# A change to a kernel

A Trainium2 kernel in Tile. Each change is traced through the code before it is run; then its result is given, and at the end why.

## The inputs

From the reference program:

~~~python
D_MODEL = 1024
BATCH = 1
SEQ = 1024
DEPTH = 2
DEC_BATCH = 1
DEC_SEQ = 64
PAST_LEN = 128
CHUNK = 64
N_A = DEPTH // 2
N_B = DEPTH - N_A
RMS_EPS = 1e-5
RW_HEAD = 64
RW_HEADS = D_MODEL // RW_HEAD
D_DECAY_LORA = 64
D_AAA_LORA = 64
D_GATE_LORA = 160
LNX_EPS = 64e-5
HEAD_DIM = 64
N_Q_HEADS = D_MODEL // HEAD_DIM
N_KV_HEADS = 4
GROUP = N_Q_HEADS // N_KV_HEADS
WINDOW = 128
WIN_CHUNKS = WINDOW // CHUNK
ROT_DIM = HEAD_DIM // 4
ROPE_THETA = 500000.0
ATTN_SCALE = 1.0 / math.sqrt(HEAD_DIM)
NEG_INF = -1e30
D_FF = ((8 * D_MODEL // 3 + 255) // 256) * 256
kernel_name = "yoco_rwkv7_swa_sink_stream_step"
_drawn_inputs = setup_inputs
def setup_inputs(seed: int = 0) -> dict:
    key = jax.random.key(seed)
    ks = iter(jax.random.split(key, 48))
    nrm = lambda shape, scale: jax.random.normal(next(ks), shape, jnp.float32) * scale
    gain = lambda shape: 1.0 + nrm(shape, 0.02)
    D = D_MODEL
    KVW = N_KV_HEADS * HEAD_DIM
    QW = N_Q_HEADS * HEAD_DIM
    return {
        "x_prompt": nrm((BATCH, SEQ, D), 1.0),
        "x_sample": nrm((DEC_BATCH, DEC_SEQ, D), 1.0),
        "state_wkv": nrm((N_A, DEC_BATCH, RW_HEADS, RW_HEAD, RW_HEAD), 0.5),
        "state_shift": nrm((N_A, DEC_BATCH, D), 1.0),
        "cache_k": nrm((DEC_BATCH, WINDOW, N_KV_HEADS, HEAD_DIM), 1.0),
        "cache_v": nrm((DEC_BATCH, WINDOW, N_KV_HEADS, HEAD_DIM), 1.0),
        "norm_mix": gain((DEPTH, D)),
        "norm_ffn": gain((DEPTH, D)),
        "rw_mu": jax.random.uniform(next(ks), (N_A, 6, D), jnp.float32),
        "rw_w_rkv": nrm((N_A, 3, D, D), D ** -0.5),
        "rw_w0": -1.5 + nrm((N_A, D), 1.0),
        "rw_w1": nrm((N_A, D, D_DECAY_LORA), D ** -0.5),
        "rw_w2": nrm((N_A, D_DECAY_LORA, D), 0.1 * D_DECAY_LORA ** -0.5),
        "rw_a0": nrm((N_A, D), 0.1),
        "rw_a1": nrm((N_A, D, D_AAA_LORA), D ** -0.5),
        "rw_a2": nrm((N_A, D_AAA_LORA, D), 0.5 * D_AAA_LORA ** -0.5),
        "rw_g1": nrm((N_A, D, D_GATE_LORA), D ** -0.5),
        "rw_g2": nrm((N_A, D_GATE_LORA, D), D_GATE_LORA ** -0.5),
        "rw_k_k": 0.85 + nrm((N_A, D), 0.02),
        "rw_k_a": gain((N_A, D)),
        "rw_r_k": nrm((N_A, RW_HEADS, RW_HEAD), 0.1),
        "rw_lnx_w": gain((N_A, D)),
        "rw_lnx_b": nrm((N_A, D), 0.02),
        "rw_w_o": nrm((N_A, D, D), D ** -0.5),
        "kv_norm": gain((D,)),
        "w_kv": nrm((D, 2 * KVW), D ** -0.5),
        "b_kv": nrm((2 * KVW,), 0.02),
        "w_q": nrm((N_B, D, QW), D ** -0.5),
        "b_q": nrm((N_B, QW), 0.02),
        "attn_sinks": nrm((N_B, N_KV_HEADS, GROUP), 1.0),
        "w_o": nrm((N_B, QW, D), QW ** -0.5),
        "b_o": nrm((N_B, D), 0.02),
        "ffn_w_in": nrm((DEPTH, D, 2 * D_FF), D ** -0.5),
        "ffn_w_out": nrm((DEPTH, D_FF, D), D_FF ** -0.5),
        "norm_final": gain((D,)),
    }
def setup_inputs(seed=0):
    import zlib
    import numpy as np
    out = dict(_drawn_inputs(seed))
    spreads = {}
    factors = {'norm_ffn': 2.966,
     'rw_w1': 6.173,
     'rw_w2': 5.738,
     'rw_k_k': 30.844,
     'rw_lnx_w': 4.653,
     'rw_lnx_b': 4.156,
     'kv_norm': 8.184,
     'b_kv': 8.128,
     'b_q': 8.0,
     'attn_sinks': 64.0,
     'b_o': 16.154,
     'norm_final': 23.221}
    for name, (base, spread) in spreads.items():
        noise = np.random.default_rng([zlib.crc32(name.encode()), seed]).standard_normal(out[name].shape)
        drawn = base * np.exp(spread * noise) if base else spread * noise
        out[name] = __import__('jax').numpy.asarray(drawn.astype(out[name].dtype))
    for name, factor in factors.items():
        out[name] = (out[name] * factor).astype(out[name].dtype)
    return out
~~~

## The kernel

This version passes the check below. Parts that the changes do not touch are left out, as marked.

~~~python
import math
from collections import deque, namedtuple
from contextlib import ExitStack
import concourse.bass as bass
import concourse.tile as tile
from concourse import mybir
from concourse._compat import with_exitstack
F32 = mybir.dt.float32
F32R = mybir.dt.float32r
AF = mybir.ActivationFunctionType
ALU = mybir.AluOpType
AX = mybir.AxisListType
PSUM = bass.MemoryType.PSUM
DRAM = bass.MemoryType.DRAM
EM05 = math.exp(-0.5)
LNX_EPS = 64e-5
def bc(ap, n):
    return ap.unsqueeze(len(ap.shape)).broadcast_to(list(ap.shape) + [n])
def mid(ap, n):
    return ap.unsqueeze(1).broadcast_to([ap.shape[0], n] + list(ap.shape[1:]))
class Two:
    def __init__(self, tc):
        self.tc, self.pe = tc, 0
    def at(self, pe, rest):
        self.pe, self.tc.cur_priority = int(pe * 1000000), int(rest * 1000000)
    def __enter__(self):
        self.rest, self.tc.cur_priority = self.tc.cur_priority, self.pe
    def __exit__(self, *a):
        self.pe, self.tc.cur_priority = self.tc.cur_priority, self.rest
        return False
class Rwkv:
    def __init__(self, tc, sb, ps, cst, scr):
        self.tc, self.nc, self.sb, self.ps, self.c, self.scr = tc, tc.nc, sb, ps, cst, scr
        self.n = 0
        self.two = Two(tc)
    def t(self, shape, tag, bufs=1, dt=F32):
        self.n += 1
        return self.sb.tile(shape, dt, name=f"r_{tag}_{self.n}", tag=tag, bufs=bufs)
    def p(self, shape, tag, bufs):
        self.n += 1
        return self.ps.tile(shape, F32, name=f"p_{tag}_{self.n}", tag=tag, bufs=bufs)
    def pp(self):
        return self.p([128, 512], "rp", 2)
    def pc(self):
        return self.p([128, 512], "rc", 2)
    def mm(self, *a, **k):
        with self.two:
            self.nc.tensor.matmul(*a, **k)
    def tr(self, *a):
        with self.two:
            self.nc.tensor.transpose(*a)
    def tmp(self, n=64):
        return self.t([128, 8, 65], "rt", 3)[:, :, :n]
    def start(self):
        nc = self.nc
        self.W = self.sb.tile([128, 8, 64], F32, name="W", tag="W", bufs=1)
        nc.gpsimd.memset(self.W, 0.0)
    def prep(self, ch):
        nc, c = self.nc, self.c
        V, S, G = nc.vector, nc.scalar, nc.gpsimd
        r = self.t([128, 8, 64], "r_r")
        k = self.t([128, 8, 64], "r_k")
        a = self.t([128, 8, 64], "r_a")
        s = self.t([128, 8, 64], "r_s", 2)
        flat = lambda x: x.rearrange("p a b -> p (a b)")
        for x, n in ((s, "s"), (k, "k"), (a, "a"), (r, "r")):
            nc.sync.dma_start(flat(x), self.scr[n][ch])
        kkr, sq = self.tmp(), self.tmp()
        G.tensor_tensor(out=kkr, in0=k, in1=bc(c["k_k"], 64), op=ALU.mult)
        S.activation(sq, kkr, AF.Square)
        pn = self.pp()[0:64, 0:16].rearrange("p (par j) -> p par j", par=2)
        for j in range(8):
            self.mm(pn[:, :, j], lhsT=sq[:, j, :], rhs=c["bd"][:, 0:128:64], start=True, stop=True)
        n4 = self.t([128, 32], "n4")
        for q in range(4):
# ... lines 76 to 81 left out
        IP, P = s, self.tmp(65)
# ... lines 83 to 85 left out
        S.activation(IP, s, AF.Exp, scale=-1.0)
        PC = self.t([128, 8], "PC", 3)
        V.tensor_copy(PC, P[:, :, 63])
        AR = self.t([128, 8, 2, 64], "AR", 3)
        BK = self.t([128, 8, 2, 64], "BK")
        V.tensor_tensor(out=AR[:, :, 1, :], in0=r, in1=P, op=ALU.mult)
        kp = self.t([128, 8, 64], "rkr")
        V.scalar_tensor_tensor(out=kp, in0=a, scalar=-1.0, in1=bc(c["k_a"], 64), op0=ALU.add, op1=ALU.mult)
        V.scalar_tensor_tensor(out=kp, in0=kp, scalar=1.0, in1=k, op0=ALU.add, op1=ALU.mult)
        V.tensor_tensor(out=BK[:, :, 1, :], in0=kp, in1=IP, op=ALU.mult)
        V.tensor_tensor(out=a, in0=a, in1=kkr, op=ALU.mult)
        V.tensor_tensor(out=BK[:, :, 0, :], in0=a, in1=IP, op=ALU.mult)
        V.scalar_tensor_tensor(out=AR[:, :, 0, :], in0=kkr, scalar=-1.0, in1=Pex, op0=ALU.mult, op1=ALU.mult)
        G.tensor_tensor(out=kp, in0=kp, in1=r, op=ALU.mult)
        G.tensor_tensor(out=kp, in0=kp, in1=bc(c["r_k"], 64), op=ALU.mult)
        X = self.t([128, 16, 128], "G", 2)
        flat2 = lambda x: x.rearrange("p a b -> p (a b)")
        for g in range(2):
            ps = [self.pp().rearrange("p (a b) -> p a b", a=4) for _ in range(2)]
            for i in range(4):
                for par in range(2):
                    h = slice(64 * par, 64 * par + 64)
                    self.mm(ps[par][:, i, :], lhsT=flat2(BK[h, 4 * g + i]), rhs=flat2(AR[h, 4 * g + i]), start=True, stop=True)
            for par in range(2):
                V.tensor_tensor(out=X[:, 8 * par + 4 * g:8 * par + 4 * g + 4, :], in0=ps[par], in1=mid(c["mask"], 4), op=ALU.mult)
        vf = self.t([128, 8, 64], "vf", 3)
        nc.sync.dma_start(flat(vf), self.scr["v"][ch])
        pb = self.pp()
        self.mm(pb, lhsT=c["bd"], rhs=flat(kp), start=True, stop=True)
        V.tensor_tensor(out=flat(vf), in0=pb, in1=flat(vf), op=ALU.mult)
        return dict(AR=AR, BK=BK, X=X, PC=PC, vf=vf, nl=nl)
    def prep2(self, d):
        nc = self.nc
        V, S = nc.vector, nc.scalar
        AR, X = d["AR"], d["X"]
        d["W"] = self.inverse(X, d["nl"])
        Xh = X.rearrange("p (par j) t -> p j par t", par=2)
        V.tensor_copy(Xh[0:64, :, 0, 0:64], AR[0:64, :, 0, :])
        S.copy(Xh[0:64, :, 1, 0:64], AR[64:128, :, 0, :])
        flat2 = lambda x: x.rearrange("p a b -> p (a b)")
        BT = d["BT"] = self.t([128, 16, 64], "BT")
        ps = [self.pp().rearrange("p (a b) -> p a b", a=8) for _ in range(2)]
        for i in range(8):
            for par in range(2):
                h = slice(64 * par, 64 * par + 64)
                self.tr(ps[par][:, i, :], flat2(d["BK"][h, i]), self.c["id"][h, h])
        for par in range(2):
            S.copy(BT[:, 8 * par:8 * par + 8, :], ps[par])
    def inverse(self, X, nl):
        nc, c = self.nc, self.c
        V, S, G = nc.vector, nc.scalar, nc.gpsimd
        W = self.W
        Xh = X.rearrange("p (par j) t -> p j par t", par=2)
        st = self.t([128, 1024], "f4", 2)
        for q in range(4):
            d = 32 * (q % 2)
            src = Xh[d:d + 32, :, q // 2, d:d + 32].rearrange("p j t -> p t j").unsqueeze(2).broadcast_to([32, 32, 4, 8])
            S.copy(st[32 * q:32 * q + 32].rearrange("p (t g j) -> p t g j", g=4, j=8), src)
        N12 = self.t([128, 8, 32], "in12")
        S.copy(N12[0:32], Xh[0:32, :, 0, 32:64])
        S.copy(N12[64:96], Xh[0:32, :, 1, 32:64])
        NL = self.t([128, 1024], "f4", 2)
        V.transpose(out=NL, in_=st)
        NL = NL.rearrange("p (a b) -> p a b", a=32)
        V.tensor_tensor(out=NL, in0=NL, in1=mid(nl, 32), op=ALU.mult)
        one = NL.rearrange("p a b -> p (a b)")[:, 32:1024:66]
        ev = NL.rearrange("p (a two) b -> p a two b", two=2)
        Z = self.t([128, 1024], "f4", 2).rearrange("p (h c r b) -> p h c r b", h=2, c=4, r=4)
        tm = Z.rearrange("p h c r b -> p (h c r b)")[:, 0:512].rearrange("p (a b) -> p a b", b=32)
# ... lines 155 to 170 left out
        XL = Z[:, :, 0]
        q4 = lambda x: x.rearrange("p h r (q f) -> p h (r q) f", f=4)[:, :, :, 0:2]
        V.tensor_copy(q4(XL), q4(Z[:, :, 3]))
        xe = XL.rearrange("p h r (a two) -> p h r a two", two=2)
# ... lines 175 to 178 left out
        XD, WD, QT = D3[:, 0], D3[:, 1], D3[:, 2]
        for h in range(2):
            XO = Z[:, h, 1].rearrange("p a b -> p (a b)")
            V.transpose(out=XO, in_=XL[:, h].rearrange("p a b -> p (a b)"))
        for h in range(2):
            XO = Z[:, h, 1].rearrange("p a b -> p (a b)").rearrange("p (r g j) -> p j r g", r=4, g=4)
# ... lines 185 to 190 left out
        ps = self.pc()[:, 0:256].rearrange("p (a b) -> p a b", a=8)
        for j in range(8):
            for lo in (0, 64):
                self.mm(ps[lo + 32:lo + 64, j, :], lhsT=N12[lo:lo + 32, j, :], rhs=XD[lo:lo + 32, j, :],
                                 start=True, stop=True)
        S.copy(QT[32:64], ps[32:64])
        V.tensor_copy(QT[96:128], ps[96:128])
        ps = self.pc()[:, 0:256].rearrange("p (a b) -> p a b", a=8)
        for j in range(8):
            for lo in (32, 96):
                self.mm(ps[lo - 32:lo, j, :], lhsT=QT[lo:lo + 32, j, :], rhs=WD[lo:lo + 32, j, :],
                                 start=True, stop=True)
        S.copy(W[0:32, :, 32:64], ps[0:32])
        V.tensor_copy(W[64:96, :, 32:64], ps[64:96])
        return W
    def chain(self, ch, d, M):
        nc = self.nc
        V, S, G = nc.vector, nc.scalar, nc.gpsimd
        sv = self.t([128, 16, 64], "sv")
        nc.sync.dma_start(sv[64:128].rearrange("p a b -> p (a b)"), self.scr["vt"][ch * 64:ch * 64 + 64, :])
        svh = sv.rearrange("p (j par) v -> p j par v", par=2)
        V.tensor_copy(svh[0:64, :, 0, :], M[0:64])
        S.copy(svh[0:64, :, 1, :], M[64:128])
        E = lambda x: x.rearrange("p (a b) -> p a b", a=8)
        Y, U0p = E(self.p([128, 512], "ry", 1)), E(self.pc())
        X, BT, W = d["X"], d["BT"], d["W"]
        heads = [(i, i // 2, slice(64 * (i % 2), 64 * (i % 2) + 64)) for i in range(16)]
        for i, j, h in heads:
            self.mm(U0p[h, j, :], lhsT=X[:, 8 * (i % 2) + j, 0:64], rhs=sv[:, i, :], start=True, stop=True)
        for i, j, h in heads:
            self.mm(Y[h, j, :], lhsT=d["AR"][h, j, 1, :], rhs=M[h, j, :], start=j == 0, stop=False)
        U0 = self.t([128, 8, 64], "yc")
        S.copy(U0, U0p)
        Up = E(self.pc())
        for i, j, h in heads:
            self.mm(Up[h, j, :], lhsT=W[h, j, :], rhs=U0[h, j, :], start=True, stop=True)
        V.tensor_copy(svh[0:64, :, 0, :], Up[0:64])
        S.copy(svh[0:64, :, 1, :], Up[64:128])
        Sp = E(self.pc())
        for i, j, h in heads:
            self.mm(Sp[h, j, :], lhsT=BT[:, 8 * (i % 2) + j, :], rhs=sv[:, i, :], start=True, stop=True)
        for i, j, h in heads:
            self.mm(Y[h, j, :], lhsT=X[:, 8 * (i % 2) + j, 64:128], rhs=sv[:, i, :], start=False, stop=j == 7)
        Mn = self.t([128, 8, 64], "M", 2)
        V.tensor_tensor(out=Mn, in0=Sp, in1=M, op=ALU.add)
        V.tensor_tensor(out=Mn, in0=Mn, in1=bc(d["PC"], 64), op=ALU.mult)
        return Mn, Y
    def post(self, ch, d, Y):
        nc, c = self.nc, self.c
        V, S, G = nc.vector, nc.scalar, nc.gpsimd
        flat = lambda x: x.rearrange("p a b -> p (a b)")
        vf, g = d["vf"], self.t([128, 8, 64], "g")
        nc.sync.dma_start(flat(g), self.scr["g"][ch])
        G.tensor_tensor(out=vf, in0=vf, in1=bc(c["lnx_b"], 64), op=ALU.add)
        G.tensor_tensor(out=vf, in0=vf, in1=g, op=ALU.mult)
        G.tensor_tensor(out=g, in0=g, in1=bc(c["lnx_w"], 64), op=ALU.mult)
        sm = self.t([128, 4, 8], "sm", 2)
        V.tensor_reduce(out=sm[:, 0, :], in_=Y, axis=AX.X, op=ALU.add)
        V.tensor_scalar(out=sm[:, 0, :], in0=sm[:, 0, :], scalar1=-1.0 / 64, scalar2=None, op0=ALU.mult)
        yc = self.t([128, 8, 64], "yc")
        V.tensor_tensor(out=yc, in0=Y, in1=bc(sm[:, 0, :], 64), op=ALU.add)
        S.activation(Y, yc, AF.Square)
        V.tensor_reduce(out=sm[:, 1, :], in_=Y, axis=AX.X, op=ALU.add)
        V.tensor_scalar(out=sm[:, 2, :], in0=sm[:, 1, :], scalar1=1.0 / 64, scalar2=LNX_EPS, op0=ALU.mult, op1=ALU.add)
        G.tensor_tensor(out=sm[:, 3, :], in0=sm[:, 2, :], in1=c["power"], op=ALU.pow)
        G.tensor_tensor(out=yc, in0=yc, in1=bc(sm[:, 3, :], 64), op=ALU.mult)
        for j in range(8):
            self.tr(Y[0:64, j, :], yc[0:64, j, :], c["id"][0:64, 0:64])
            self.mm(Y[64:128, j, :], lhsT=yc[64:128, j, :], rhs=c["id"][64:128, 64:128], start=True, stop=True)
        V.tensor_tensor(out=g, in0=Y, in1=g, op=ALU.mult)
        V.tensor_tensor(out=vf, in0=g, in1=vf, op=ALU.add)
        nc.sync.dma_start(self.scr["z"][ch], flat(vf))
LOW = (2.5, 4.5)
D, T_P, T_S, NCH = 1024, 1024, 64, 17
NF = 22
RMS_EPS = 1e-5
TA, TB, TBJ = 512, 576, 580
SOFF = 516
SCALE = 0.125
VEC = ("norm_mix0 norm_mix1 norm_ffn0 norm_ffn1 kv_norm norm_final mu0 mu1 mu2 mu3 mu4 mu5 "
       "a0 k_k k_a r_k lnx_w lnx_b b_q b_o shift b_kv sinks").split()
RING, EXTRA, EARLY = 11, 4, 13
Pair = namedtuple("Pair", "tag hi lo")
class Dense:
    def __init__(self, tc, sb, ps, c):
        self.tc, self.nc, self.sb, self.ps, self.c = tc, tc.nc, sb, ps, c
        self.n = self.turn = 0
        self.more = self.esb = None
        self.mixed = []
        self.spare, self.early = deque("x" * RING), deque()
    def t(self, shape, tag, bufs, dt=F32, sb=None):
        self.n += 1
        return (sb or self.sb).tile(shape, dt, name=f"{tag}_{self.n}", tag=tag, bufs=bufs)
    def st(self, w=584):
        return self.t([128, w], "st", 4)
    def tmp(self):
        return self.t([128, 580], "es", 4, sb=self.esb) if self.esb else self.st()
    def hx(self):
        return self.t([128, 584], "hx", 8)
    def bank(self):
        self.n += 1
        return self.ps.tile([128, 512], F32, name=f"dp_{self.n}", tag="dp", bufs=3)
    def raw(self):
        return self.t([128, 512], "wr", 3)
    def weight(self, src, rows=128, raw=None):
        return [self.piece(src[:, o:min(o + 512, src.shape[1])], rows, raw) for o in range(0, src.shape[1], 512)]
    def piece(self, src, rows=128, raw=None):
        nc = self.nc
        n = src.shape[1]
        hi, lo = self.t([128, 512], "wh", 6, F32R), self.t([128, 512], "wl", 6, F32R)
        self.turn += 1
        x, h, l = (raw or self.raw)()[:rows, :n], hi[:rows, :n], lo[:rows, :n]
        nc.sync.dma_start(x, src)
        nc.scalar.copy(h, x)
        (nc.gpsimd if self.turn % 3 == 0 else nc.vector).tensor_tensor(out=l, in0=x, in1=h, op=ALU.subtract)
        return h, l
    @staticmethod
    def part(w, o, n):
        h, l = w[o // 512]
        o %= 512
        return h[:, o:o + n], l[:, o:o + n]
    def pair(self, late=False):
        t = (self.early if self.early and not (late and self.spare) else self.spare).popleft()
        pool, bufs = {"x": (self.sb, RING), "m": (self.more, EXTRA), "e": (self.esb, EARLY)}[t]
        return Pair(t, *[self.t([128, 580], t + n, bufs, F32R, pool) for n in "hl"])
    def free(self, *pairs):
        for p in pairs:
            if p.tag != "e":
                self.spare.append(p.tag)
            elif self.esb:
                self.early.append(p.tag)
    def split(self, x, rows=128, eng=None, late=False):
        T = x.shape[1] if len(x.shape) == 2 else x.shape[1] * x.shape[2]
        p = self.pair(late)
        hi, lo = p.hi[:rows, :T], p.lo[:rows, :T]
        if len(x.shape) == 3:
            hi, lo = (y.rearrange("p (c t) -> p c t", t=64) for y in (hi, lo))
        self.nc.scalar.copy(hi, x)
        (eng or self.nc.vector).tensor_tensor(out=lo, in0=x, in1=hi, op=ALU.subtract)
        return p
    def mm(self, ps, parts):
        last = len(parts) - 1
        for i, (wh, wl, xh, xl) in enumerate(parts):
            self.nc.tensor.matmul(ps, lhsT=wh, rhs=xh, start=i == 0, stop=False)
            self.nc.tensor.matmul(ps, lhsT=wh, rhs=xl, start=False, stop=False)
            self.nc.tensor.matmul(ps, lhsT=wl, rhs=xh, start=False, stop=i == last)
    def full(self, src, xs, groups, evac):
        w = self.weight(src)
        for off, n in groups:
            ps = self.bank()[:, :n]
            self.mm(ps, [(*self.part(w, k * 128, 128), x.hi[:, off:off + n], x.lo[:, off:off + n]) for k, x in enumerate(xs)])
            evac(off, n, ps)
    def first(self, ws, xs, groups, evac):
        (off, n), = groups
        ps = [self.bank()[:, :n] for _ in ws]
        for k, x in enumerate(xs):
            for w, p in zip(ws, ps):
                (wh, wl), xh, xl = self.part(w, k * 128, 128), x.hi[:, off:off + n], x.lo[:, off:off + n]
                self.nc.tensor.matmul(p, lhsT=wh, rhs=xh, start=k == 0, stop=False)
                self.nc.tensor.matmul(p, lhsT=wl, rhs=xh, start=False, stop=False)
                self.nc.tensor.matmul(p, lhsT=wh, rhs=xl, start=False, stop=k == 7)
        for j, p in enumerate(ps):
            evac(j, off, n, p)
    def low(self, src, M, tag):
        nc, w = self.nc, self.t([128, 8, 2, M], tag, 1, F32R, self.esb)
        n = min(8, 512 // M)
        for k in range(0, 8, n):
            x, q = self.raw()[:, :n * M], slice(k, k + n)
            nc.sync.dma_start(x, src[:, k * M:k * M + n * M])
            x = x.rearrange("p (k m) -> p k m", m=M)
            nc.scalar.copy(w[:, q, 0, :], x)
            nc.vector.tensor_tensor(out=w[:, q, 1, :], in0=x, in1=w[:, q, 0, :], op=ALU.subtract)
        return w
    def low_banks(self, tag, groups):
        self.n += len(groups)
        return [self.ps.tile([128, 512], F32, name=f"lp_{self.n}_{i}", tag=tag, bufs=2) for i in range(len(groups))]
    def low_step(self, ps, w, k, x, groups):
        M = w.shape[3]
        wk = w[:, k].rearrange("p s m -> p (s m)")
        parts = [(0, 2 * M, x.hi), (0, M, x.lo)] if M <= 64 else [(0, M, x.hi), (M, 2 * M, x.hi), (0, M, x.lo)]
        if k == 7:
            parts.reverse()
        for (o, n), p in zip(groups, ps):
            for i, (a, b, y) in enumerate(parts):
                self.nc.tensor.matmul(p[:b - a, :n], lhsT=wk[:, a:b], rhs=y[:, o:o + n],
                                      start=k == 0 and i == 0, stop=k == 7 and i == len(parts) - 1)
    def low_sum(self, p, M, n):
        t = (self.t([128, 290], "ls", 2, sb=self.esb) if n <= 290 else self.tmp())[:M, :n]
        self.nc.scalar.copy(t, p[M:2 * M, :n])
        self.nc.vector.tensor_tensor(out=t, in0=p[:M, :n], in1=t, op=ALU.add)
        return t
    def behind(self, i, before):
        info = mybir.DependencyInfo(mybir.DependencyClass.Sync, mybir.DependencyReason.DATA)
        self.tc.add_manual_dep(i.ins, before.ins.name, info, reason="order")
    def stack(self, t, x, q):
        n = x.shape[0]
        self.nc.scalar.copy(t[:n, q], x)
        self.nc.vector.tensor_tensor(out=t[n:2 * n, q], in0=x, in1=t[:n, q], op=ALU.subtract)
class Norm:
    def __init__(self, dn, T, fast=False):
        self.dn, self.T, self.fast, self.k = dn, T, fast, 0
        self.blocks = [(b, o, min(128, T - o)) for b, o in enumerate(range(0, T, 128))]
    def add(self, x):
        dn, T, nc, k = self.dn, self.T, self.dn.nc, self.k
        self.k += 1
        if k == 0:
            self.acc = dn.t([128, 584], "lo", 2)
            nc.vector.tensor_tensor(out=self.acc[:, :T], in0=x, in1=x, op=ALU.mult)
            return
        sq = dn.tmp()
        nc.scalar.activation(sq[:, :T], x, AF.Square)
        e = nc.vector if self.fast or k in (2, 4, 6, 7) else nc.gpsimd
        e.tensor_tensor(out=self.acc[:, :T], in0=self.acc[:, :T], in1=sq[:, :T], op=ALU.add)
    def finish(self):
        dn, T, nc, c = self.dn, self.T, self.dn.nc, self.dn.c
        rn = dn.t([128, 8], "rn", 2)
        ps = dn.bank()
        for b, o, n in self.blocks:
            nc.tensor.matmul(ps[:n, b:b + 1], lhsT=self.acc[:, o:o + n], rhs=c["ones"][:, 0:1], start=True, stop=True)
        out = self.rs = dn.t([128, 584], "rstd", 1)
        full = T // 128
        for r, q in ((128, slice(0, full)), (T % 128, slice(full, full + 1))):
            if r and q.stop > q.start:
                nc.scalar.activation(rn[:r, q], ps[:r, q], AF.Sqrt, scale=1.0 / D, bias=c["eps_r"][:r])
                nc.vector.reciprocal(out=rn[:r, q], in_=rn[:r, q])
        dgs = dn.t([128, 584], "lo", 2)
        f, r = 128 * full, T % 128
        nc.vector.tensor_tensor(out=dgs[:, :f].rearrange("p (b q) -> p b q", q=128), in0=mid(c["id"], full), in1=bc(rn[:, 0:full], 128), op=ALU.mult)
        if r:
            nc.vector.tensor_scalar(out=dgs[:r, f:T], in0=c["id"][:r, :r], scalar1=rn[:r, full:full + 1], scalar2=None, op0=ALU.mult)
        yield
        for g, w, n in ((0, f, 128), (f, r, r)):
            if w:
                p = dn.bank()
                nc.tensor.matmul(p[:, :w], lhsT=c["ones"][:n, :], rhs=dgs[:n, g:g + w], start=True, stop=True)
                nc.scalar.copy(out[:, g:g + w], p[:, :w])
def go(job, *sides):
    for _ in job:
        for s in sides:
            next(s, None)
    for s in sides:
        for _ in s:
            pass
def several(n, gen):
    while True:
        for _ in range(n):
            if next(gen, gen) is gen:
                return
        yield
@with_exitstack
def tile_stream_step(ctx: ExitStack, tc: tile.TileContext, I, O):
    nc = tc.nc
    V, S, G = nc.vector, nc.scalar, nc.gpsimd
    cp = ctx.enter_context(tc.tile_pool(name="const", bufs=1))
    sb = ctx.enter_context(tc.tile_pool(name="dense", bufs=1))
    ps = ctx.enter_context(tc.tile_pool(name="psum", bufs=1, space=PSUM))
    dp = ctx.enter_context(tc.tile_pool(name="scratch", bufs=1, space=DRAM))
# ... lines 448 to 451 left out
    def load(half):
        hs = []
        for j in range(8):
            h = dn.hx()
            nc.sync.dma_start(h[:, 1:513], xin[half][:, j, :512])
            if half == "B":
                nc.sync.dma_start(h[:, SOFF + 1:SOFF + 65], xin[half][:, j, 512:576])
                G.memset(h[:, 513:SOFF + 1], 0.0)
            hs.append(h)
        return hs
    def const(n):
        c[n] = cp.tile(list(I[n].shape), F32, name="c_" + n, tag=n)
        nc.sync.dma_start(c[n], I[n])
    for n, w, x in (("eps_r", 1, RMS_EPS), ("power", 8, -0.5)):
        c[n] = cp.tile([128, w], F32, name=n, tag=n)
        G.memset(c[n], x)
    S.activation(cp.tile([128, 1], F32, name="warm", tag="warm"), c["eps_r"], AF.Sqrt)
    hA = load("A")
    const("id")
    vecs = cp.tile([128, 8 * len(VEC)], F32, name="vecs", tag="vecs")
    nc.sync.dma_start(vecs, I["vecs"])
    vec = {n: vecs[:, 8 * i:8 * i + 8] for i, n in enumerate(VEC)}
    c.update({n: vec[n] for n in ("k_k", "k_a", "r_k", "lnx_w", "lnx_b")})
    c["ones"] = cp.tile([128, 128], F32, name="ones", tag="ones")
    G.memset(c["ones"], 1.0)
    mu1 = cp.tile([128, 48], F32, name="mu1", tag="mu1")
    i0 = 8 * VEC.index("mu0")
    V.tensor_scalar(out=mu1, in0=vecs[:, i0:i0 + 48], scalar1=-1.0, scalar2=1.0, op0=ALU.mult, op1=ALU.add)
    scr = {n: dp.tile([NCH, 128, 512], F32, name="s_" + n, tag="s_" + n) for n in ("r", "k", "a", "g", "v", "z", "s")}
    scr["vt"] = dp.tile([NCH * 64, D], F32, name="s_vt", tag="s_vt")
    hlast = cp.tile([128, 8], F32, name="hlast", tag="hlast")
    shout = cp.tile([128, 2, 8], F32, name="shout", tag="shout")
    def put(name, half, j, stg):
        c0 = halves[half][2]
        dst = scr[name][c0:c0 + 8, :, j * 64:j * 64 + 64].rearrange("c p t -> p c t")
        nc.sync.dma_start(dst, stg[:, 0:512].rearrange("p (c t) -> p c t", t=64))
        if half == "B":
            nc.sync.dma_start(scr[name][16, :, j * 64:j * 64 + 64], stg[:, SOFF:SOFF + 64])
    def inputs(half, hs):
# ... lines 491 to 493 left out
        T = TA if half == "A" else TBJ
# ... lines 495 to 506 left out
        for j, h in enumerate(hs):
            if j in pool:
                G.tensor_tensor(out=h[:, 1:T + 1], in0=h[:, 1:T + 1], in1=rs[:, :T], op=ALU.mult)
            else:
                i = V.scalar_tensor_tensor(out=h[:, 1:T + 1], in0=h[:, 1:T + 1], scalar=vec["norm_mix0"][:, j:j + 1], in1=rs[:, :T],
                                           op0=ALU.mult, op1=ALU.mult)
                if half == "A" and j:
                    dn.behind(i, dn.mixed[j - 1])
            if half == "A":
# ... lines 516 to 526 left out
    def mix(hs, m, T, xs, late):
        for j, h in enumerate(hs):
            x = dn.tmp()[:, :T]
            S.activation(x, h[:, 1:T + 1], AF.Identity, scale=mu1[:, 8 * m + j:8 * m + j + 1])
            dn.mixed.append(V.scalar_tensor_tensor(out=x, in0=h[:, 0:T], scalar=vec[f"mu{m}"][:, j:j + 1], in1=x, op0=ALU.mult, op1=ALU.add))
            xs.append(dn.split(x, eng=G if j % (2 if T == TA else 4) else V, late=late))
            yield
    copy_out = {"A": V.tensor_copy, "B": S.copy}
    mixed = {"A": (TA, [(0, 512)]), "B": (TBJ, [(0, 290), (290, 290)])}
    def streamed(hs, half, name, step):
        for k, _ in enumerate(mixes(half, hs, name)):
            yield
            step(k, xs[half + name][k])
            dn.free(xs[half + name][k])
    def decay(half, hs):
        T, groups = mixed[half]
        c0 = halves[half][2]
        ps = dn.low_banks("rp", groups)
        yield from streamed(hs, half, "w", lambda k, x: dn.low_step(ps, low["w1"], k, x, groups))
        y = dn.pair(late=half == "B")
        for (o, n), p in zip(groups, ps):
            x, q = dn.low_sum(p, 64, n), slice(o, o + n)
            S.activation(x, x, AF.Tanh)
            dn.stack(y.hi, x, q)
# ... lines 551 to 553 left out
        def summed(hh, ch, n, sg):
            acc, out = dn.bank(), dn.st()
            for j in range(4):
                nc.tensor.matmul(acc[:, j * n:j * n + n], lhsT=sg[:n, j * 128:j * 128 + 128], rhs=c["tri"][:n, :n], start=True, stop=True)
            copy_out[half](out[:, :4 * n].rearrange("p (c j t) -> p c j t", j=4, t=64), acc[:, :4 * n].rearrange("p (j c t) -> p c j t", j=4, t=64))
            nc.sync.dma_start(scr["s"][ch:ch + n // 64, :, hh * 256:hh * 256 + 256].rearrange("c p f -> p c f"),
                              out[:, :4 * n].rearrange("p (c f) -> p c f", f=256))
# ... lines 561 to 564 left out
        for hh in range(2):
# ... lines 566 to 573 left out
            for b, (o, ch, n) in enumerate(blocks):
                p, sg = dn.bank(), dn.st()
                nc.tensor.matmul(p[:n, :], lhsT=y.hi[:, o:o + n], rhs=wa, start=True, stop=False)
                nc.tensor.matmul(p[:n, :], lhsT=y.lo[:97, o:o + n], rhs=wb[:97], start=False, stop=True)
                S.activation(sg[:n, :512], p[:n, :], AF.Sigmoid)
                if old:
# ... lines 580 to 585 left out
    def rate(half, hs, two):
        T, groups = mixed[half]
        ps = dn.low_banks("rc", groups)
        yield from streamed(hs, half, "a", lambda k, x: dn.low_step(ps, low["a1"], k, x, groups))
        two.append(dn.pair(late=half == "B"))
        y = two[0].hi
        for (o, n), p in zip(groups, ps):
            dn.stack(y, dn.low_sum(p, 64, n), slice(o, o + n))
        yield
        for j in range(8):
            if j % 2 == 0:
# ... lines 597 to 600 left out
                V.tensor_tensor(out=wb[:64], in0=x, in1=wa[:64], op=ALU.subtract)
            stg, m = dn.st(), slice(j % 2 * 128, j % 2 * 128 + 128)
            for o, n in groups:
                p = dn.bank()[:, :n]
                nc.tensor.matmul(p, lhsT=wa[:, m], rhs=y[:, o:o + n], start=True, stop=False)
                nc.tensor.matmul(p, lhsT=wb[:64, m], rhs=y[:64, o:o + n], start=False, stop=True)
                S.activation(stg[:, o:o + n], p, AF.Sigmoid, bias=vec["a0"][:, j:j + 1])
            put("a", half, j, stg)
            yield
    def gate(half, hs, two):
        T, groups = mixed[half]
        pa, pb = (dn.low_banks(t, groups) for t in ("rp", "rc"))
        def step(k, x):
            dn.low_step(pa, low["g1a"], k, x, groups)
            dn.low_step(pb, low["g1b"], k, x, groups)
        yield from streamed(hs, half, "g", step)
        sga, gb = dn.t([128, 584], "lo", 2), two[0].lo
        for (o, n), a, b in zip(groups, pa, pb):
            S.activation(sga[:, o:o + n], a[:, :n], AF.Sigmoid)
            x = dn.low_sum(b, 32, n)
            S.activation(x, x, AF.Sigmoid)
            dn.stack(gb, x, slice(o, o + n))
            S.copy(gb[64:96, o:o + n], x)
        ga = dn.split(sga[:, :T], late=half == "B")
        yield
        for j in range(8):
            if j % 2 == 0:
                x, wa, wb = dn.raw(), *(dn.t([128, 512], t, 6, F32R) for t in ("wh", "wl"))
                a, b = slice(0, 256), slice(256, 512)
                nc.sync.dma_start(x[:, a], I["g2a"][:, j * 128:j * 128 + 256])
                nc.sync.dma_start(x[:32, b], I["g2b"][:, j * 128:j * 128 + 256])
# ... lines 632 to 637 left out
            for o, n in groups:
                p, q = dn.bank()[:, :n], slice(o, o + n)
                nc.tensor.matmul(p, lhsT=wa[:96, 256 + m:256 + m + 128], rhs=gb[:96, q], start=True, stop=False)
                nc.tensor.matmul(p, lhsT=wa[:, m:m + 128], rhs=ga.hi[:, q], start=False, stop=False)
                nc.tensor.matmul(p, lhsT=wa[:, m:m + 128], rhs=ga.lo[:, q], start=False, stop=False)
# ... lines 643 to 653 left out
                nc.tensor.transpose(p[:, b * 128:b * 128 + 128], stg[:, b * 128:b * 128 + 128], c["id"])
# ... lines 655 to 660 left out
                nc.tensor.transpose(p[:64, :128], stg[:, SOFF:SOFF + 64], c["id"])
# ... lines 662 to 685 left out
    def all(gen):
        for _ in gen:
            pass
    def take(n, gen):
        for _ in range(n):
            next(gen, None)
            yield
    def both(*gens):
        while [g for g in gens if next(g, g) is not g]:
            yield
    def held(gen):
        for _ in range(8):
            while not dn.spare:
                yield
            next(gen)
            yield
    def wait(n):
        for _ in range(n):
            yield
    def chain(*gens):
        for g in gens:
            yield from g
    def mixed_in(half, get, xs, res):
        T, groups, c0 = halves[half]
        for j in range(8):
            x = get()[:, :T]
            nc.sync.dma_start(x.rearrange("p (c t) -> p c t", t=64),
                              scr["z"][c0:c0 + T // 64, :, j * 64:j * 64 + 64].rearrange("c p t -> p c t"))
            xs.append(dn.split(x))
            nc.sync.dma_start(x, xin[half][:, j, :])
            res.append(x)
            yield
    def mix_out(half, xs, norm):
        T, groups, c0 = halves[half]
        for j, x in enumerate(norm.x):
            dn.full(I["rwo"][j], xs, groups,
                    lambda o, n, p: V.tensor_tensor(out=x[:, o:o + n], in0=p, in1=x[:, o:o + n], op=ALU.add))
            norm.add(x)
            if j == 7:
                dn.free(*xs)
            yield
    def fresh(half, x, fast=False):
        n = Norm(dn, halves[half][0], fast)
        n.x, n.rs = x, None
        return n
    def normed(norm, gain, xs):
        T = norm.T
        if norm.rs is None:
            yield from norm.finish()
            yield
        for j in range(8):
            x = dn.st()[:, :T]
            V.scalar_tensor_tensor(out=x, in0=norm.x[j][:, :T], scalar=vec[gain][:, j:j + 1], in1=norm.rs[:, :T],
                                   op0=ALU.mult, op1=ALU.mult)
            xs.append(dn.split(x, eng=G if j % 2 else V))
            yield
    class Ffn:
        def __init__(self, half, l, x, xs, keep=1):
            self.l, self.x, self.xs, self.keep, self.acts = l, x, xs, keep, {}
            self.T, self.groups, _ = halves[half]
# ... lines 746 to 782 left out
        def main(self):
            for f in range(NF):
                self.up(f)
                if f % 2 == 0 and 0 < f <= NF - 2 * self.keep:
                    all(self.down(f - 2))
                yield
        def rest(self, norm):
            def add(m, _):
                norm.add(self.x[m][:, :self.T])
            for f in range(NF - 2 * self.keep, NF, 2):
                yield from self.down(f, after=add if f == NF - 2 else None)
    def final(half, norm, x, o=0):
        yield from norm.finish()
        rs = norm.rs
        yield
        n = norm.T
        for j in range(8):
            y = x[j][:, o:o + n]
            V.scalar_tensor_tensor(out=y, in0=y, scalar=vec["norm_final"][:, j:j + 1], in1=rs[:, :n], op0=ALU.mult, op1=ALU.mult)
            nc.sync.dma_start(O["y" + half][:, j, o:o + n], y)
            yield
    def prio(p):
        tc.cur_priority = int(p * 1000000)
    prio(0)
    ectx = ExitStack()
    dn.esb = ectx.enter_context(tc.tile_pool(name="early", bufs=1, side="right"))
# ... lines 809 to 811 left out
    first = inputs("A", hA)
# ... lines 813 to 818 left out
    two = {"A": [], "B": []}
# ... lines 820 to 833 left out
    rsb = rctx.enter_context(tc.tile_pool(name="rwkv", bufs=1, side="right"))
# ... lines 835 to 837 left out
    M = rw.t([128, 8, 64], "M", 2)
    G.memset(M, 0.0)
    def recur(chunks, M, base, low):
# ... lines 841 to 843 left out
        for i, ch in enumerate(chunks):
# ... lines 845 to 849 left out
            M, Y = rw.chain(ch, d, M)
# ... lines 851 to 857 left out
    M = recur(range(8), M, 1, LOW[0])
# ... lines 859 to 867 left out
    M = recur(range(8, 16), M, 3, LOW[1])
    nc.sync.dma_start(O["wkv_p"], M.rearrange("p a b -> p (a b)"))
    M = rw.t([128, 8, 64], "M", 2)
    nc.sync.dma_start(M.rearrange("p a b -> p (a b)"), I["s0"])
    M = recur([16], M, 3.5, LOW[1] + 0.4)
# ... lines 873 to 879 left out
    F = Ffn("A", 0, xA, x0)
    all(F.main())
    rctx.close()
    asb = ctx.enter_context(tc.tile_pool(name="attn", bufs=1, side="right"))
    A = Attention(tc, asb, ps, c, dn, vec, I, O)
    dn.more = asb
# ... lines 886 to 903 left out
    F = Ffn("B", 0, xB, x0)
# ... lines 905 to 921 left out
    F = Ffn("A", 1, xA, x0, keep=2)
# ... lines 923 to 931 left out
    F = Ffn("B", 1, xB, x0)
# ... lines 933 to 939 left out
class Attention:
    def __init__(self, tc, sb, ps, c, dn, vec, I, O):
        self.tc, self.nc, self.sb, self.ps, self.c, self.dn, self.vec, self.I, self.O = tc, tc.nc, sb, ps, c, dn, vec, I, O
        nc = self.nc
        t = lambda shape, n: sb.tile(shape, F32, name=n, tag=n, bufs=1)
        self.kT, self.kS = t([128, 2, T_P], "kT"), t([128, 2, 192], "kS")
        self.v, self.vC, self.vS = t([128, 8, 256], "vtok"), t([128, 256], "vC"), t([64, 256], "vS")
        self.swapped = t([128, 576], "swapped")
        nc.gpsimd.memset(self.swapped, 0.0)
        nc.sync.dma_start(self.kS[:, :, 0:128], I["ck"])
        nc.sync.dma_start(self.vC, I["cv"])
        self.n = 0
    def t(self, shape, tag, bufs):
        self.n += 1
        return self.sb.tile(shape, F32, name=f"a_{tag}_{self.n}", tag=tag, bufs=bufs)
    def rope(self, x, dst, T, groups, cs):
        nc, t = self.nc, self.swapped
        for a in (0, 64):
            nc.sync.dma_start(t[a:a + 8, :T], x[a + 8:a + 16, :T])
            nc.sync.dma_start(t[a + 8:a + 16, :T], x[a:a + 8, :T])
        nc.vector.tensor_tensor(out=t[:, :T], in0=t[:, :T], in1=cs[:, 1, :T], op=ALU.mult)
        for o, n, to in dst:
            a, b, y = cs[:, 0, o:o + n], t[:, o:o + n], x[:, o:o + n]
            if len(to.shape) == 3:
                a, b, y = (z.rearrange("p (c t) -> p c t", t=64) for z in (a, b, y))
            nc.gpsimd.tensor_tensor(out=to, in0=y, in1=a, op=ALU.mult)
            nc.vector.tensor_tensor(out=to, in0=to, in1=b, op=ALU.add)
    def angles(self, half, T):
        cs = self.t([128, 2, 576], "cs", 1)
        self.nc.sync.dma_start(cs[:, :, :T], self.I["cs" + half])
        return cs
    def keys(self, half, xs, hv, cs):
        nc, dn, I, O = self.nc, self.dn, self.I, self.O
# ... lines 973 to 983 left out
                nc.tensor.transpose(p[:, b * 128:b * 128 + 128], stg[:, b * 128:b * 128 + 128], self.c["id"])
# ... lines 985 to 987 left out
                nc.tensor.transpose(p[:64, :128], stg[:, 512:576], self.c["id"])
# ... lines 989 to 1010 left out
    def queries(self, half, xs, hv, cs):
        T, groups, _ = hv
        q = self.q = self.t([128, 9, 8, 64], "q", 1)
        yield from self.late(self.I["wq"], 8, xs, groups, "b_q",
                             lambda j, stg: self.rope(stg, [(0, T, q[:, :T // 64, j, :])], T, groups, cs))
    def attend(self, half):
        for i in range(8 if half == "A" else 9):
            self.chunk(half, i, self.q)
    def chunk(self, half, i, q):
        nc, dn, c = self.nc, self.dn, self.c
        V, S, G = nc.vector, nc.scalar, nc.gpsimd
# ... lines 1022 to 1031 left out
        for m in range(2):
            sc = []
            mx = self.t([128, 6, 4], "mx", 2)
            for par in range(2):
                self.n += 1
                p = self.ps.tile([128, 512], F32, name=f"sc_{self.n}", tag="rc", bufs=2)[:, :2 * nk].rearrange("p (a k) -> p a k", a=2)
# ... lines 1038 to 1049 left out
            P = []
# ... lines 1051 to 1061 left out
            po = self.ps.tile([128, 512], F32, name=f"po_{self.n}", tag="ry", bufs=1)[:, :256]
            for par in range(2):
# ... lines 1064 to 1068 left out
                pt = self.ps.tile([128, 512], F32, name=f"pt_{self.n}", tag="rp", bufs=2).rearrange("p (s g q) -> p s g q", s=2, g=2)
# ... lines 1070 to 1072 left out
                        nc.tensor.transpose(pt[0:n, si, g, :], e[:, g, at:at + n], c["id"])
# ... lines 1074 to 1080 left out
    def outputs(self, hv, xs):
        T, q = hv[0], self.q
        for j in range(8):
            xs.append(self.dn.split(q[:, :T // 64, j, :]))
            yield
    def out(self, xs, x, hv, norm):
        nc, dn, I = self.nc, self.dn, self.I
        T, groups, _ = hv
        for j in range(8):
            dn.full(I["wo"][j], xs, groups,
                    lambda o_, n, p: nc.vector.scalar_tensor_tensor(
                        out=x[j][:, o_:o_ + n], in0=p, scalar=self.vec["b_o"][:, j:j + 1], in1=x[j][:, o_:o_ + n],
                        op0=ALU.add, op1=ALU.add))
            norm.add(x[j][:, :T])
            if j == 7:
                dn.free(*xs)
            yield
# ... lines 1098 to 1102 left out
    tiles = lambda w: w.reshape(8, 128, -1, 128).transpose(2, 1, 0, 3).reshape(-1, 128, 1024)
# ... lines 1104 to 1138 left out
def _constants():
# ... lines 1140 to 1144 left out
    mask = np.tile(np.concatenate([exc, inc], 1), (2, 1))
# ... lines 1146 to 1150 left out
    def cs(pos):
        ang = pos.astype(f32)[:, None] * inv[None, :]
        out = np.zeros((128, 2, len(pos)), f32)
        out[:, 0] = 1
        for b in (0, 8, 64, 72):
            out[b:b + 8, 0], out[b:b + 8, 1] = np.cos(ang).T, np.sin(ang).T * (1 if b % 64 else -1)
        return out
# ... lines 1158 to 1160 left out
_OUT = {"yA": (128, 8, 512), "yB": (128, 8, 576), "wkv_p": (128, 512), "wkv_s": (128, 512), "shift_p": (128, 8), "shift_s": (128, 8),
        "k_p": (128, 2, 128), "k_s": (128, 2, 128), "v_p": (128, 256), "v_s": (128, 256)}
def _unlay(o):
    import numpy as np
    tok = lambda x: x.transpose(2, 1, 0).reshape(-1, D)
    yA, yB = tok(o["yA"]), tok(o["yB"])
    wkv = lambda x: x.reshape(2, 64, 8, 64).transpose(2, 0, 3, 1).reshape(1, 1, 16, 64, 64)
    key = lambda x: x.transpose(2, 1, 0).reshape(1, 128, 4, 64)
    val = lambda x: x.reshape(1, 128, 4, 64)
    sh = lambda x: x.T.reshape(1, 1, D)
    r = (np.concatenate([yA, yB[:512]], 0)[None], yB[512:][None], wkv(o["wkv_p"]), sh(o["shift_p"]), key(o["k_p"]), val(o["v_p"]),
         wkv(o["wkv_s"]), sh(o["shift_s"]), key(o["k_s"]), val(o["v_s"]))
    return tuple(np.ascontiguousarray(x) for x in r)
def kernel(**inputs):
    import concourse.bacc as _bacc
    import concourse.tile as _tile
    from concourse.bass_utils import run_bass_kernel_spmd as _run
    nc = _bacc.Bacc("TRN2", target_bir_lowering=False, num_devices=1)
    arrays = _lay(inputs)
    I = {n: nc.dram_tensor("in_" + n, x.shape, mybir.dt.from_np(x.dtype), kind="ExternalInput").ap() for n, x in arrays.items()}
    O = {n: nc.dram_tensor("out_" + n, s, F32, kind="ExternalOutput").ap() for n, s in _OUT.items()}
    with _tile.TileContext(nc, schedule_with_timeline_sim=True) as tc:
        tile_stream_step(tc, I, O)
    r = _run(nc, [{"in_" + n: x for n, x in arrays.items()}], core_ids=[0])
    return _unlay({n: r.results[0]["out_" + n] for n in _OUT})
~~~

## The check

Each version is built for the chip and then run in the instruction-level simulator with its race detector on. The run must end, and the outputs must be finite and agree with the reference within bounds. A version can fail by a data race, a semaphore race, a deadlock, NaN or inf, wrong values, a read of memory that it has not written, or a refusal by the build. The simulator fills memory that was never written with NaN and refuses most reads of bytes that still belong to an earlier tile. Tile gives a tile its slot at its first write; tiles of one tag take their slots in the order in which the code first writes them, while other ready work may be reordered; a deadlock over slots is found when the kernel is built.

## Change 1, to the kernel above

~~~diff
--- before.py
+++ after.py
@@ -45,7 +45,7 @@
         return self.p([128, 512], "rc", 2)
     def mm(self, *a, **k):
         with self.two:
-            self.nc.tensor.matmul(*a, **k)
+            return self.nc.tensor.matmul(*a, **k)
     def tr(self, *a):
         with self.two:
             self.nc.tensor.transpose(*a)
@@ -124,13 +124,11 @@
         S.copy(Xh[0:64, :, 1, 0:64], AR[64:128, :, 0, :])
         flat2 = lambda x: x.rearrange("p a b -> p (a b)")
         BT = d["BT"] = self.t([128, 16, 64], "BT")
-        ps = [self.pp().rearrange("p (a b) -> p a b", a=8) for _ in range(2)]
-        for i in range(8):
-            for par in range(2):
-                h = slice(64 * par, 64 * par + 64)
-                self.tr(ps[par][:, i, :], flat2(d["BK"][h, i]), self.c["id"][h, h])
-        for par in range(2):
-            S.copy(BT[:, 8 * par:8 * par + 8, :], ps[par])
+        for g in range(2):
+            ps = self.pp()
+            for i in range(4):
+                self.tr(ps[:, 128 * i:128 * i + 128], flat2(d["BK"][:, 4 * g + i]), self.c["id"])
+            S.copy(flat2(BT[:, 8 * g:8 * g + 8, :]), ps)
     def inverse(self, X, nl):
         nc, c = self.nc, self.c
         V, S, G = nc.vector, nc.scalar, nc.gpsimd
@@ -217,8 +215,12 @@
         heads = [(i, i // 2, slice(64 * (i % 2), 64 * (i % 2) + 64)) for i in range(16)]
         for i, j, h in heads:
             self.mm(U0p[h, j, :], lhsT=X[:, 8 * (i % 2) + j, 0:64], rhs=sv[:, i, :], start=True, stop=True)
-        for i, j, h in heads:
-            self.mm(Y[h, j, :], lhsT=d["AR"][h, j, 1, :], rhs=M[h, j, :], start=j == 0, stop=False)
+        out = lambda j, par: Y[64 * (j % 2):64 * (j % 2) + 64, j // 2 * 2 + par, :]
+        def seen(par):
+            h = slice(64 * par, 64 * par + 64)
+            return [self.mm(out(j, par), lhsT=d["AR"][h, j, 1, :], rhs=M[h, j, :], start=par == 0 and j < 2, stop=False) for j in range(8)]
+        even = seen(0)
+        by = G.memset(self.t([1, 1], "by", 2), 0.0)
         U0 = self.t([128, 8, 64], "yc")
         S.copy(U0, U0p)
         Up = E(self.pc())
@@ -228,9 +230,14 @@
         S.copy(svh[0:64, :, 1, :], Up[64:128])
         Sp = E(self.pc())
         for i, j, h in heads:
-            self.mm(Sp[h, j, :], lhsT=BT[:, 8 * (i % 2) + j, :], rhs=sv[:, i, :], start=True, stop=True)
-        for i, j, h in heads:
-            self.mm(Y[h, j, :], lhsT=X[:, 8 * (i % 2) + j, 64:128], rhs=sv[:, i, :], start=False, stop=j == 7)
+            self.mm(Sp[h, j, :], lhsT=BT[:, i, :], rhs=sv[:, i, :], start=True, stop=True)
+        odd = seen(1)
+        for i, first in ((by, even[-1]), (odd[0], by)):
+            info = mybir.DependencyInfo(mybir.DependencyClass.Sync, mybir.DependencyReason.DATA)
+            self.tc.add_manual_dep(i.ins, first.ins.name, info, reason="rows")
+        for q in range(0, 8, 2):
+            for j, par in ((q, 0), (q + 1, 0), (q, 1), (q + 1, 1)):
+                self.mm(out(j, par), lhsT=X[:, 8 * par + j, 64:128], rhs=sv[:, 2 * j + par, :], start=False, stop=q == 6 and par == 1)
         Mn = self.t([128, 8, 64], "M", 2)
         V.tensor_tensor(out=Mn, in0=Sp, in1=M, op=ALU.add)
         V.tensor_tensor(out=Mn, in0=Mn, in1=bc(d["PC"], 64), op=ALU.mult)
@@ -254,9 +261,8 @@
         V.tensor_scalar(out=sm[:, 2, :], in0=sm[:, 1, :], scalar1=1.0 / 64, scalar2=LNX_EPS, op0=ALU.mult, op1=ALU.add)
         G.tensor_tensor(out=sm[:, 3, :], in0=sm[:, 2, :], in1=c["power"], op=ALU.pow)
         G.tensor_tensor(out=yc, in0=yc, in1=bc(sm[:, 3, :], 64), op=ALU.mult)
-        for j in range(8):
-            self.tr(Y[0:64, j, :], yc[0:64, j, :], c["id"][0:64, 0:64])
-            self.mm(Y[64:128, j, :], lhsT=yc[64:128, j, :], rhs=c["id"][64:128, 64:128], start=True, stop=True)
+        for q in range(0, 8, 2):
+            self.tr(flat(Y[:, q:q + 2, :]), flat(yc[:, q:q + 2, :]), c["id"])
         V.tensor_tensor(out=g, in0=Y, in1=g, op=ALU.mult)
         V.tensor_tensor(out=vf, in0=g, in1=vf, op=ALU.add)
         nc.sync.dma_start(self.scr["z"][ch], flat(vf))
~~~

### Trace

1. The hunks, in diff order.
 - `Rwkv.mm` now returns the matmul instruction.
 - `prep2`: 16 transposes of [64,128] into two `rp` banks become 8 of [128,128], four per bank. `BT` slot order changes.
 - `chain`, first part: `Y` is addressed by `out(j, par)`. `seen(0)` runs here, and a [1,1] GpSimd memset `by` is added (tag `by`, 2 slots, pool `rwkv`).
 - `chain`, second part: `Sp` reads `BT[:, i, :]`. `seen(1)` comes after it, with two manual Sync edges. The last 16 matmuls into `Y` are reordered, with a new `stop`.
 - `post`: four [128,128] transposes replace eight transposes and eight identity matmuls.

2. `mm`: does returning inside `with self.two` lose anything? `__exit__` still restores the priority and returns False, so the value passes through. Only the `seen` callers use it. `.ins` is taken from an engine call's result the same way in `Dense.behind`.

3. `prep2` values: `flat2(d["BK"][:, 4*g+i])` is [128, 128], with partition 64·par+ch and column 64·s+t. Its transpose has row 64·s+t and column 64·par+ch, at bank columns 128i to 128i+127.
 - g=0, i=0: columns 0–63 are j=0 par 0 and 64–127 are par 1. They land in BT slots 0 and 1.
 - g=0, i=3: j=3, slots 6 and 7.
 - g=1, i=3: bank columns 384–511, j=7, slots 14 and 15.
 So the slot is 2j+par. `heads` gives i with j=i//2 and par=i%2, so `BT[:, i, :]` is the right head. Rows keep the (s, t) order that `sv` needs (rows 0–63 the solved part, 64–127 the values).

4. `prep2` memory: four times 128 fp32 columns fill one 2 KiB bank exactly. Operands are fp32 SBUF, the output is PSUM, and `c["id"]` is the full identity, already used at 128 wide. `prep` writes both halves of `BK` (`BK[:, :, 1, :]` and `BK[:, :, 0, :]`) on all 128 partitions before. Each bank is evacuated whole by one `S.copy`, and the two copies cover all 16 slots of `BT`. With only one `rp` tile requested per trip, pressure on that tag falls.

5. `Y` layout: `out(j, par)` is partitions 64·(j%2), slot 2·(j//2)+par.
 - (0,0): lower, slot 0. (1,0): upper, slot 0. (0,1): lower, slot 1.
 - (5,1): upper, slot 5. (7,1): upper, slot 7.
 The 16 pairs fill 2 halves × 8 slots once each. Reductions in `post` run over the innermost 64 values per partition and slot, which is still one token of one head.

6. Does `post` restore the layout that `g` and `vf` use (partition 64·par+v, slot j, column t)? For q=2, `flat(yc[:, 2:4, :])` has partition 64·(j%2)+t and column 64·par+v, for j=2,3. The transpose gives partition 64·par+v and column 64·(j%2)+t, stored in slots 2 and 3, hence slot q+j%2=j. For q=6 the slots are 6 and 7. It matches. The writes follow the second reduction's read of `Y` through `sm` and `yc`, so data dependencies order them.

7. Accumulation bits: is every first write into the bank an overwrite? `start=par == 0 and j < 2` is true for j=0 (partitions 0–63) and j=1 (64–127). By the Trainium skill's PSUM page, each clears the whole 2 KiB bank on the quadrants that it writes. Even j=2..7 then find clear bits in slots 2, 4, 6 and overwrite. No even matmul touches an odd slot's columns, so the odd ones with start False also overwrite. Outputs are 64 partitions, so no inactive partition of a quadrant has its bit set. The final 16 accumulate on set bits.

8. `stop`: q=6, par=1 gives (6,1) and (7,1), the last writes to the lower and upper halves. Each half's group opens and closes once.

9. Row tiles: `lhsT=d["AR"][h, j, 1, :]` sits on partitions 0–63 for par 0 and 64–127 for par 1. Before, par 0 wrote only the lower half of the bank and par 1 the upper. Now both row tiles write both halves. The PSUM page states that two TensorE writes from different row tiles of one tiling mode into one bank × quadrant collide unless software orders them. Can odd[0] run beside even[7]? `by` has a Sync edge on `even[-1]`, and odd[0] a Sync edge on `by`. The argument order is that of `behind`, where the first instruction waits. GpSimd therefore waits for completion of even[7], and the matmul waits for the memset. The tensor page states that matmuls complete in program order, so even[0..6] are finished too.

10. Only odd[0] carries the edge. Can odd[1] pass it while the engine is idle, waiting on the `U0` copy? Tile keeps queue order between TensorE instructions on the same bank of one tensor; what it does not add is a semaphore across row tiles. odd[1..7] stay behind odd[0], and even[0..7] ahead of it. The `start` scheme rests on that same order. The manual edge supplies the one missing wait.

11. odd[7] (rows 64–127) is followed by the K=128 matmul into `out(0, 0)`, same bank, without a semaphore. Is that another row-tile conflict? The measured collision is between different row tiles of one tiling mode; a full-height matmul also uses rows 64–127, so it does not run in a disjoint strip beside odd[7]. `rate` puts a K=128 and then a K=64 matmul into one bank back to back, the mirrored direction. The Trainium skill does not state this direction in words, so a small risk stays.

12. Cycle check: even needs `AR` and `M`; `by` needs even; odd needs `by`. Nothing that even, `U0`, `Up` or `Sp` needs comes from `by`. `by` makes the GpSimd instructions behind it wait for the even matmuls. `by` holds one of two slots, freed after its memset, and grows the pool by tens of bytes. Nobody reads it. The one-partition fp32 SBUF memset is a legal GpSimd operand.

13. Later reads of `M`: odd reads `M` after `Sp`, before `Mn`, which takes the other `M` slot and itself reads `M`. Tile's release covers the additional readers. `X`, `sv` and `AR` are alive in `chain` as before; `AR` has 3 slots.

14. Forecast: layouts, bits and slots agree. The riskiest new access is odd[0] writing the quadrants that even wrote from another row tile; the pair of Sync edges through `by` closes it. Residual doubt is the half-to-full step in 11 and how the builder draws manual cross-engine edges. A pass is expected.

Verdict before the run: it passes the check (chance of passing: 86 in 100).

### Result

The version passed the check. It also gave the right result on a Trainium2 chip.

## Why change 1 passed

A near version failed with a data race:

~~~text
PsumBankConflict: PSUM bank conflict (core 0): PE WRITE(p_ry_55_2823) and the earlier PE WRITE(p_ry_55_2823) both use PSUM bank 7, partitions 0-31, and nothing orders them: the earlier instruction is PE instruction #1050 and engine PE is only synchronized with PE instructions through #1028. PSUM collision: two Tensor Engine matmuls from different row tiles (stationary operands at SBUF partitions 0 and 64, tiling mode 64x64) write the same PSUM bank quadrant (partitions 0-63 and 0-63) without ordering. The PE array runs different row tiles of one tiling mode concurrently; on trn2 this is NRT error 1004 (PSUM_COLLISION) at 4 or more fp32 columns per matmul and silently wrong sums at 1-2 column [cut]
~~~

From that version to this one:

~~~diff
--- before.py
+++ after.py
@@ -221,4 +221,5 @@
             return [self.mm(out(j, par), lhsT=d["AR"][h, j, 1, :], rhs=M[h, j, :], start=par == 0 and j < 2, stop=False) for j in range(8)]
         even = seen(0)
+        by = G.memset(self.t([1, 1], "by", 2), 0.0)
         U0 = self.t([128, 8, 64], "yc")
         S.copy(U0, U0p)
@@ -226,7 +227,4 @@
         for i, j, h in heads:
             self.mm(Up[h, j, :], lhsT=W[h, j, :], rhs=U0[h, j, :], start=True, stop=True)
-        odd = seen(1)
-        info = mybir.DependencyInfo(mybir.DependencyClass.Sync, mybir.DependencyReason.DATA)
-        self.tc.add_manual_dep(odd[0].ins, even[-1].ins.name, info, reason="rows")
         V.tensor_copy(svh[0:64, :, 0, :], Up[0:64])
         S.copy(svh[0:64, :, 1, :], Up[64:128])
@@ -234,4 +232,8 @@
         for i, j, h in heads:
             self.mm(Sp[h, j, :], lhsT=BT[:, i, :], rhs=sv[:, i, :], start=True, stop=True)
+        odd = seen(1)
+        for i, first in ((by, even[-1]), (odd[0], by)):
+            info = mybir.DependencyInfo(mybir.DependencyClass.Sync, mybir.DependencyReason.DATA)
+            self.tc.add_manual_dep(i.ins, first.ins.name, info, reason="rows")
         for q in range(0, 8, 2):
             for j, par in ((q, 0), (q + 1, 0), (q, 1), (q + 1, 1)):
~~~

The risk is `Y`'s bank. Through `out(j, par)`, stationary rows 0–63 (par 0) and rows 64–127 (par 1) now both write both halves. In the kernel before the change, `Y[h, j, :]` kept each row tile in its own quadrants. The Trainium skill's PSUM page says that TensorE writes from different row tiles of one tiling mode into one bank × quadrant collide unless software orders them.

The near version had a direct Sync edge from `odd[0]` to `even[-1]`, both on PE. Its message still reports two PE writes to one `ry` tile, with stationary operands at partitions 0 and 64, and PE synchronized only through #1028 while the earlier write is #1050. Only the matmuls of `seen` write that tile from 64-row stationary operands, so the pair is an even and an odd matmul. By that message the same-engine edge gave PE no completion wait that covers it; how the builder dropped it is not printed.

Here the edge runs through another engine: `(by, even[-1])` makes GpSimd wait for the last even matmul, and `(odd[0], by)` makes PE wait for GpSimd. Matmuls complete in program order, so all eight are done. `odd` also moved behind `Sp` in the code, and `Sp` waits for the copies out of `Up`; if the scheduler keeps that order, that PE wait may cover the even matmuls too, since the matmuls into `Up` follow them in the code, though only `by` names them. Which of the two would suffice alone was not run.

The trace in hindsight. The forecast was right. Step 9 found the deciding risk: two row tiles now share quadrants, and the path through `by` asks PE to wait for completion of `even[-1]`. Step 11 rested partly on a guess, that a full-height matmul does not collide with the preceding `odd[7]`; the simulator raised nothing there and the chip run gave the right result. Step 14's doubt about manual cross-engine edges is not settled by the pass alone, because `Sp`'s wait for the copies out of `Up` may also order the pair if the scheduler kept `odd` behind `Sp`. The trace did not contrast a same-engine edge with one through another engine.

To carry over. When a change lets matmuls from two row tiles of one tiling mode write the same PSUM bank and quadrants, look for a real completion wait or an explicit drain between them: in this build a PE-to-PE Sync edge did not provide one, while the version with the edge routed through a GpSimd instruction, and the later tile's matmuls moved behind `Sp` in the code, passed.
